# A change to a kernel

A Trainium2 kernel in raw Bass. Each change is traced through the code before it is run; then its result is given, and at the end why.

## The inputs

From the reference program:

~~~python
D_MODEL = 1024
BATCH = 1
SEQ = 256
DEPTH = 2
GRID_W = 64
CTX_LEN = 256
N_EVEN = (DEPTH + 1) // 2
N_ODD = DEPTH // 2
D_FF = 4 * D_MODEL
N_MOD = 6
EPS = 1e-6
F32 = jnp.float32
MLA_HEADS = 8
MLA_NOPE = 64
MLA_ROPE = 32
MLA_V = 64
MLA_QK = MLA_NOPE + MLA_ROPE
MLA_Q_RANK = 3 * D_MODEL // 8
MLA_KV_RANK = D_MODEL // 4
ROPE_THETA = 10000.0
Q_BLOCK = 128
GLA_HEADS = 4
GLA_DK = 64
GLA_DV = 128
GLA_GATE_RANK = 16
GLA_GATE_NORM = 16.0
GLA_CHUNK = 64
GDN_HEADS = 8
GDN_DK = 64
GDN_DV = 128
GDN_CONV = 3
GDN_CHUNK = 64
EVEN_SPLITS = (MLA_Q_RANK, MLA_KV_RANK, MLA_ROPE,
               GLA_HEADS * GLA_DK, GLA_HEADS * GLA_DK, GLA_HEADS * GLA_DV, GLA_HEADS * GLA_DV,
               2 * GLA_GATE_RANK)
EVEN_IN = 2240
MIX_WIDTH = MLA_HEADS * MLA_V + GLA_HEADS * GLA_DV
GDN_QKV = 2 * GDN_HEADS * GDN_DK + GDN_HEADS * GDN_DV
ODD_SPLITS = (GDN_QKV, GDN_HEADS * GDN_DV, 2 * GDN_HEADS, 2 * GDN_HEADS)
ODD_IN = 3104
GDN_WIDTH = GDN_HEADS * GDN_DV
ATT_HEADS = 8
def setup_inputs(seed=0):
    out = dict(first_inputs(seed))
    for name, value in second_inputs(seed + 1).items():
        if name != "x":
            out[name + "_2"] = value
    return out
def setup_inputs(seed=0):
    import zlib
    import numpy as np
    out = dict(_drawn_inputs(seed))
    spreads = {}
    factors = {'mla_q_norm': 8.0,
     'mla_kv_norm': 5.23,
     'gla_gate_bias': 3.865,
     'gla_o_norm': 3.458,
     'gdn_o_norm': 2.942,
     'conv_b_2': 25.657,
     'b_igate_2': 64.0,
     'attn_out_norm_2': 8.026,
     'mlstm_out_norm_2': 14.235}
    for name, (base, spread) in spreads.items():
        noise = np.random.default_rng([zlib.crc32(name.encode()), seed]).standard_normal(out[name].shape)
        drawn = base * np.exp(spread * noise) if base else spread * noise
        out[name] = jnp.asarray(drawn.astype(out[name].dtype))
    for name, factor in factors.items():
        out[name] = (out[name] * factor).astype(out[name].dtype)
    return out
~~~

## The kernel

This version passes the check below. Parts that the changes do not touch are left out, as marked.

~~~python
import math
from contextlib import ExitStack
import numpy as np
import concourse.bass as bass
from concourse import mybir
F32 = mybir.dt.float32
F32R = mybir.dt.float32r
I32 = mybir.dt.int32
U32 = mybir.dt.uint32
ALU = mybir.AluOpType
ACT = mybir.ActivationFunctionType
AX = mybir.AxisListType
ds = bass.ds
P = 128
D = 1024
KD = D // P
TL = 256
TC = 256
TA = TL + TC
EPS = 1e-6
PANEL = 2048
PC = PANEL // KD
# ... lines 23 to 32 left out
FFN = 2816
D_FF = 4096
# ... lines 35 to 40 left out
def small_layout():
    common = [
# ... lines 43 to 47 left out
        ("ffn_pre", 2 * KD), ("ffn_post", 2 * KD),
        ("a_log", 16), ("dt_bias", 16), ("b_ig", 8), ("b_fg", 8),
    ]
    early = [
        ("gla_f", P), ("gla_b", P), ("kpe_swap", P), ("chunk_start", TA),
        ("mla_q", TL), ("mla_qc", 1), ("kr_cos", TL), ("kr_sin", TL), ("gate_up", 4 * P), ("gate_bias", 4),
    ]
    late = [("rot", P), ("lev_f", LEVELS * 64), ("lev_b", LEVELS * 64), ("eye64", 64), ("causal", 2 * TL), ("invf", 1)]
# ... lines 56 to 63 left out
def panel_plan():
# ... lines 65 to 67 left out
    mlp = [PANEL] * (2 * D_FF // PC)
    ffn = [PANEL] * (3 * FFN // PC)
    return [first + mlp, delta + mlp, hybrid + ffn, hybrid + ffn]
PLANS = panel_plan()
PLAN = sum(PLANS, [])
def shape_constants():
# ... lines 74 to 84 left out
    c["chunk_start"] = np.broadcast_to((np.arange(TA) % CH != 0)[None, :], (P, TA))
# ... lines 86 to 122 left out
    c["causal"] = np.concatenate([np.where(s <= j + t * P, 0.0, NEG) for t in range(2)], axis=1)
# ... lines 124 to 128 left out
def layout_small(x):
# ... lines 130 to 136 left out
    gate = np.zeros((64, 2, 256), np.float32)
    gate[32:48, 0] = x["gla_gate_up"][0, 0]
    gate[48:64, 1] = x["gla_gate_up"][0, 1]
    put("gate_up", gate.reshape(64, 512))
    put("gate_bias", columns(x["gla_gate_bias"][0]))
    for name, key in (("ada_b", "ada_b"), ("b_mod", "b_mod_2"), ("norm1", "norm1_w"), ("norm2", "norm2_w"),
# ... lines 143 to 147 left out
                      ("ffn_post", "ffn_norm_post_2")):
# ... lines 149 to 163 left out
def down_panels(w):
    n = w.shape[0] // PC
    return list(w.reshape(n, 2, P, D).transpose(0, 2, 1, 3).reshape(n, P, PANEL))
def layout_panels(x):
# ... lines 168 to 171 left out
    feat = np.concatenate([cq, ckv, np.zeros((D, 32), np.float32), glow, kpe, kpe, gq, gk, gg], axis=1)
# ... lines 173 to 182 left out
    def mlp(w1, w2):
# ... lines 184 to 188 left out
    out += mlp(x["mlp_w1"][0], x["mlp_w2"][0])
    w = x["gdn_w_in"][0]
    ab = w[:, 3072:].reshape(D, 4, GDN_HEADS)[:, :, GDN_ORDER].reshape(KD, P, 32)
    out += tall(w[:, 2048:3072]) + [padded(ab.transpose(1, 0, 2).reshape(P, 256))]
    out += tall(w[:, 1024:2048]) + tall(w[:, :1024])
    out += tall(x["gdn_w_out"][0]) + mlp(x["mlp_w1"][1], x["mlp_w2"][1])
    for l in range(2):
# ... lines 196 to 198 left out
        out += tall(np.concatenate([cq, ka, qm, km, om, ki, ki, np.zeros((D, P), np.float32)], axis=1))
        out += tall(va) + tall(vm)
        small = np.concatenate([wi, im, fm, np.zeros((D, 16), np.float32)], axis=1)
# ... lines 202 to 204 left out
        gate = tall(x["w_gate_up_2"][l][:, :FFN])
        up = tall(x["w_gate_up_2"][l][:, FFN:])
        downs = down_panels(x["w_down_2"][l])
        out += [gate[0], up[0]]
        for n in range(len(downs)):
            out += gate[n + 1:n + 2] + up[n + 1:n + 2] + [downs[n]]
    assert len(out) == len(PLAN), (len(out), len(PLAN))
    return np.stack(out)
def layout_rows(x):
    return np.concatenate([w.T.reshape(N_MOD, P, D) for w in (*x["ada_w"], *x["w_mod_2"])])
def layout_conditions(x):
    c = np.stack([x["c"][0], x["c_ctx"].reshape(D), x["c_2"][0]])
    return np.ascontiguousarray(np.broadcast_to(c, (P, 3, D)))
# ... lines 218 to 225 left out
class Program:
    def __init__(self, nc, ctx, panels, rows, conditions, small, xin, pos, out):
# ... lines 228 to 233 left out
        self.wh = self.sb("w_high", [P, 2, PANEL], F32R)
        self.wl = self.sb("w_low", [P, 2, PANEL], F32R)
        assert nc.sbuf_base - self.split_at == 4 * PANEL * 4
        self.cst = self.sb("constants", [P, SMALL_CHIP])
        self.xT = self.sb("x_features", [P, KD, TA])
        self.mod1 = [self.sb(f"mod1_{l}", [P, N_MOD, 2]) for l in range(2)]
        self.mod2 = [self.sb(f"mod2_{l}", [P, N_MOD, 1]) for l in range(2)]
        self.ps = ctx.enter_context(nc.psum_tensor("banks", [P, 8, 512], F32))
# ... lines 242 to 247 left out
        self.slots = self.sb("mod_rows", [P, ROWS, D])
        self.cond = [self.sb(f"silu_condition_{v}", [P, D]) for v in range(2)]
# ... lines 250 to 262 left out
    def c(self, name):
        _, at, width = SMALL[name]
        return self.cst[:, at:at + width]
    def take(self, count, sem, per_panel, first=0):
        ms = list(range(self.m, self.m + count))
        self.m += count
        for j, m in enumerate(ms):
            self.ends[m] = (sem, first + per_panel * (j + 1))
        return ms
    def landed_count(self, m):
        return 16 * (m // RAW + 1)
    def in_loop(self, value, m, q):
        if q is None:
            return value(m)
        return q * (value(m + PER_LOOP) - value(m)) + value(m)
    def split_act(self, act, m, q=None):
# ... lines 279 to 282 left out
            act.wait_ge(sem, self.in_loop(lambda x: self.ends[x][1], m - 2, q))
        self.nc.scalar.activation(self.wh[:, m % 2, 0:width], self.raw[:, slot, 0:width],
                                  ACT.Copy).then_inc(self.w_high, 1)
    def split_dve(self, dve, m, q=None):
        slot, width = m % RAW, PLAN[m]
        dve.wait_ge(self.w_high, self.in_loop(lambda x: x + 1, m, q))
        self.nc.vector.tensor_tensor(self.wl[:, m % 2, 0:width], self.raw[:, slot, 0:width],
                                     self.wh[:, m % 2, 0:width].bitcast(F32),
                                     ALU.subtract).then_inc(self.w_split, 1)
    def split_upto(self, which, eng, m):
        while self.split_next[which] <= m:
            (self.split_act if which == "act" else self.split_dve)(eng, self.split_next[which])
            self.split_next[which] += 1
    def presplit(self, count=2):
        @self.block.scalar
        def _(act):
            self.split_upto("act", act, self.m + count - 1)
        @self.block.vector
        def _(dve):
# ... lines 302 to 314 stand in the diff
        @self.block.sync
        def _(sp):
            n = self.streamed
            while n < RAW:
                sp.dma_start(self.raw[:, n, :], self.panels[n, :, :]).then_inc(self.landed[n], 16)
                n += 1
            turns = (total - n) // RAW
            with sp.Fori(0, turns) as q:
                for s in range(n, n + RAW):
                    sp.wait_ge(self.w_split, q * RAW + (s - RAW + 1))
                    sp.dma_start(self.raw[:, s % RAW, :],
                                 self.panels[ds(q * RAW + s, 1), :, :].rearrange("a p n -> p (a n)")
                                 ).then_inc(self.landed[s % RAW], 16)
            for n in range(n + turns * RAW, total):
                sp.wait_ge(self.w_split, n - RAW + 1)
                sp.dma_start(self.raw[:, n % RAW, :], self.panels[n, :, :]).then_inc(self.landed[n % RAW], 16)
        self.streamed = total
    def silu(self, name, source, cond):
        landed, ready = self.sem(f"{name}_landed"), self.sem(f"{name}_ready")
# ... lines 334 to 342 left out
    def first_modulation(self, name, ready, mod, bias, scope):
        nc, groups = self.nc, FIRST // GROUP
        buf = self.sb(f"{name}_rows", [P, FIRST, D], ctx=scope)
        junk = self.sb(f"{name}_junk", [P, 2, D], ctx=scope)
# ... lines 347 to 369 left out
    def beside_modulation(self, name, layer, first, count, per_panel, ready, mod, bias):
# ... lines 371 to 380 left out
        def step(which, eng, p):
            if which != "dve":
                return
            if p == 0:
                for w in ready:
                    eng.wait_ge(*w)
            for i in range(p * per_panel, min((p + 1) * per_panel, count)):
                eng.wait_ge(landed[i % ROWS], 16 * (i // ROWS + 1))
                for v in range(2):
                    if i or v:
                        eng.wait_ge(done, 2 * i + v)
                    nc.vector.scalar_tensor_tensor(
                        self.slots[:, i % ROWS, :] if v else self.scratch[:], self.slots[:, i % ROWS, :], 1.0,
                        self.cond[v][:], ALU.mult, ALU.mult,
                        accum_out=mod[:, first + i, v:v + 1]).then_inc(done, 1)
                if i == count - 1:
                    eng.wait_ge(done, 2 * count)
                    part = mod[:, first:first + count, :]
                    nc.vector.tensor_tensor(part, part, spread(bias[:, first:first + count], 2, 2),
                                            ALU.add).then_inc(out, 1)
        return step, [(out, 1)]
    def modulation(self, name, layer, first, count, ready, nv, mod, bias):
# ... lines 403 to 405 left out
        halvings = D.bit_length() - 1
        sums = nv * (halvings + 1)
        steps = sums + 2
        @self.block.gpsimd
        def _(pool):
# ... lines 411 to 415 left out
            def block(q, s, target, again):
# ... lines 417 to 423 left out
                for n in range(1, halvings + 1):
                    half = D >> n
# ... lines 426 to 430 left out
                wait(sums)
# ... lines 432 to 452 left out
    def rstd(self, tmp, name, src, src_ready, groups, n, dim, matrix, bank=0, squares=None,
# ... lines 454 to 457 left out
        if squares is None:
            squares = self.sb(f"{name}_squares", [P, nb, n], ctx=tmp)
        r = self.sb(f"{name}_rstd", [P, g, n], ctx=tmp)
        root = self.sb(f"{name}_root", [P, g, n], ctx=tmp)
        sq_ready, summed, root_ready, ready = (
            self.sem(f"{name}_{s}") for s in ("squares_ready", "summed", "root_ready", "rstd_ready"))
        nbanks = (g + per_bank - 1) // per_bank
        sums = self.ps[:, bank:bank + nbanks, :].rearrange("p b n -> p (b n)")[:, 0:g * n]\
            .rearrange("p (g n) -> p g n", n=n)
        @self.block.scalar
        def _(act):
            for b in range(nb):
# ... lines 470 to 475 left out
                nc.scalar.activation(squares[:, b, :], src[:, b, :], ACT.Square).then_inc(sq_ready, 1)
            act.wait_ge(summed, 1)
            first = ACT.Sqrt if g == 1 else ACT.Ln
            nc.scalar.activation(root[:], sums, first, bias=self.c("eps"), scale=1.0 / dim).then_inc(root_ready, 1)
# ... lines 480 to 483 left out
        def _(pe):
            for i, blocks in enumerate(groups):
                for b in blocks:
                    pe.wait_ge(sq_ready, b + 1)
                    last = nc.tensor.matmul(sums[:, i, :], matrix, squares[:, b, :],
# ... lines 489 to 491 left out
        def _(dve):
            if meanwhile is not None:
# ... lines 494 to 497 left out
        return r, squares, [(ready, 1)]
    def split_blocks(self, name, a, a_ready, high, low, counts=None):
        nc = self.nc
        nb = a.shape[1]
        h_ready, ready = self.sem(f"{name}_high_ready"), self.sem(f"{name}_split_ready")
        @self.block.scalar
        def _(act):
            for k in range(nb):
                act.wait_ge(a_ready, k + 1 if counts is None else counts[k])
# ... lines 507 to 514 left out
    def norm_modulate(self, name, weight, mod, nv, shift, scale, n, high, low, ready, bank=0, work=None,
# ... lines 516 to 518 left out
        with ExitStack() as tmp:
            x = self.xT[:, :, 0:n]
            gain = self.sb(f"{name}_gain", [P, KD, nv], ctx=tmp)
            scaled, normed, high_ready, split = (self.sem(f"{name}_{s}") for s in (
                "scaled", "normed", "high_ready", "split_ready"))
            half = n // nv
            part = lambda buf, k, v: buf[:, k, v * half:(v + 1) * half]
            t = (scaled_x if scaled_x is not None else self.sb(f"{name}_scaled_x", [P, KD, n], ctx=tmp))
            def scale_x(dve, _):
                for w in ready(0) if callable(ready) else ready:
                    dve.wait_ge(*w)
                self.dve_chain.then(dve, nc.vector.scalar_tensor_tensor(
                    gain[:], mod[:, scale:scale + KD, 0:nv], 1.0, spread(weight, 2, nv), ALU.add, ALU.mult))
                for k in range(KD):
# ... lines 533 to 535 left out
                    for v in range(nv):
                        last = nc.vector.tensor_scalar(part(t, k, v), part(x, k, v), gain[:, k, v:v + 1],
                                                       None, ALU.mult)
                    last.then_inc(scaled, 1)
            r, _, r_ready = self.rstd(tmp, name, x, ready, [list(range(KD))], n, D, self.c("ones"), bank, work,
                                      meanwhile=scale_x)
            @self.block.vector
            def _(dve):
                for w in r_ready:
                    dve.wait_ge(*w)
                for step in range(KD + 1):
                    k = step
                    if k < KD:
                        dve.wait_ge(scaled, k + 1)
                        nc.vector.tensor_tensor(t[:, k, :], t[:, k, :], r[:, 0, :],
                                                ALU.mult).then_inc(normed, 1)
                    k = step - 1
# ... lines 553 to 560 left out
            def _(act):
                for k in range(KD):
                    act.wait_ge(normed, k + 1)
# ... lines 564 to 568 left out
    def linear(self, name, panels, per_panel, nblocks, product, evac, x_ready, engines=("dve", "act"),
# ... lines 570 to 573 left out
        ms = self.take(panels, done, per_panel)
# ... lines 575 to 591 left out
        def take_out(which, eng):
            for w in after:
                eng.wait_ge(*w)
            for p, m in enumerate(ms):
                self.split_upto(which, eng, min(m + 1, ms[-1]))
                if beside is not None:
# ... lines 598 to 609 left out
    def features(self, high, low, n, nk, offset):
        def product(q, m, bank):
            return self.product3(bank[:, 0:n],
                                 lambda k: self.wh[:, m % 2, offset(q, k):offset(q, k) + P],
                                 lambda k: self.wl[:, m % 2, offset(q, k):offset(q, k) + P],
                                 lambda k: high[:, k, 0:n], lambda k: low[:, k, 0:n], nk)
        return product
    def tokens(self, high, low, tiles, width, nk):
        def product(q, m, bank):
            t = q % tiles
            return self.product3(bank[:, 0:width],
                                 lambda k: high[:, k, t * P:(t + 1) * P], lambda k: low[:, k, t * P:(t + 1) * P],
                                 lambda k: self.wh[:, m % 2, k * width:(k + 1) * width],
                                 lambda k: self.wl[:, m % 2, k * width:(k + 1) * width], nk)
        return product
    def copy_out(self, target):
        def evac(q, which, eng, bank):
            dst = target(q)
            src = bank[:, 0:dst.shape[-1]]
            if which == "act":
                return self.nc.scalar.activation(dst, src, ACT.Copy)
            return self.nc.vector.tensor_copy(dst, src)
        return evac
    def add_gated(self, mod, gate, nv, n):
        half = n // nv
        def evac(q, which, eng, bank):
            for v in range(nv):
                x = self.xT[:, q, v * half:(v + 1) * half]
                last = self.nc.vector.scalar_tensor_tensor(
                    x, bank[:, v * half:(v + 1) * half], mod[:, gate + q, v:v + 1], x, ALU.mult, ALU.add)
            return last
        return evac
    def feed_forward(self, name, chunks, gated, n, high, low, a_ready, y, y_free):
# ... lines 643 to 648 stand in the diff
        first = self.m
        kinds = [("up", 0, u) for u in range(ups)]
        for c in range(chunks):
            if c + 1 < chunks:
                kinds += [("up", c + 1, u) for u in range(ups)]
            kinds += [("down", c, 0)]
        m_of = {}
        for kind, c, u in kinds:
# ... lines 657 to 663 stand in the diff
        hid = self.sb(f"{name}_hidden", [P, 2, n], ctx=tmp)
        hh = self.sb(f"{name}_hidden_h", [P, per, 2, n], F32R, ctx=tmp)
        hl = self.sb(f"{name}_hidden_l", [P, per, 2, n], F32R, ctx=tmp)
        ps = self.ps
        def pe_up(pe, cs, q=None):
            c = cs if q is None else q * per + cs
            for u in range(ups):
                self.wait_split(pe, m_of["up", cs, u], q)
                m = m_of["up", cs, u]
                if u == 0 and cs >= 1:
                    pe.wait_ge(h_ready, c)
                for b in range(2):
                    if cs == 0 and u == 0 and b == 0:
                        self.operand_wait = lambda k: pe.wait_ge(a_ready[0][0], k + 1)
                    last = self.product3(ps[:, 2 * u + b, 0:n],
                                         lambda k: self.wh[:, m % 2, k * PC + b * P:k * PC + (b + 1) * P],
                                         lambda k: self.wl[:, m % 2, k * PC + b * P:k * PC + (b + 1) * P],
# ... lines 681 to 687 stand in the diff
            pe.wait_ge(hid_ready, c + 1)
            for g in range(4):
                if cs > 0 or g >= 2:
                    pe.wait_ge(y_ready, c * 4 + (g - 1))
                for o in (2 * g, 2 * g + 1):
                    last = self.product3(ps[:, 4 + o % 4, 0:n],
                                         lambda k: self.wh[:, m % 2, k * D + o * P:k * D + (o + 1) * P],
                                         lambda k: self.wl[:, m % 2, k * D + o * P:k * D + (o + 1) * P],
                                         lambda k: hh[:, cs % per, k, :], lambda k: hl[:, cs % per, k, :], 2)
                last.then_inc(down_done, 1)
        def act_up(act, cs, q=None):
            c = cs if q is None else q * per + cs
            if cs >= 1:
                act.wait_ge(h_ready, c)
            act.wait_ge(up_done, c * ups + 1)
            nc.scalar.activation(act_buf[:], ps[:, 0:2, 0:n], ACT.Silu if gated else ACT.Relu).then_inc(r_ready, 1)
        def act_high(act, cs, q=None):
# ... lines 705 to 711 stand in the diff
            dve.wait_ge(r_ready, c + 1)
            dve.wait_ge(up_done, (c + 1) * ups)
            if cs >= 1:
                dve.wait_ge(hid_ready, c)
            if gated:
                ins = nc.vector.tensor_tensor(hid[:], act_buf[:], ps[:, 2:4, 0:n], ALU.mult)
            else:
                ins = nc.vector.scalar_tensor_tensor(hid[:], ps[:, 0:2, 0:n], 0.0, act_buf[:], ALU.max, ALU.mult)
            ins.then_inc(h_ready, 1)
        def dve_low(dve, cs, q=None):
            c = cs if q is None else q * per + cs
            dve.wait_ge(hh_ready, c + 1)
            nc.vector.tensor_tensor(hl[:, cs % per], hid[:], hh[:, cs % per].bitcast(F32),
                                    ALU.subtract).then_inc(hid_ready, 1)
        def dve_add(dve, cs, q=None, groups=range(4)):
            c = cs if q is None else q * per + cs
            for g in groups:
                dve.wait_ge(down_done, c * 4 + (g + 1))
                src, dst = ps[:, 4 + 2 * (g % 2):6 + 2 * (g % 2), 0:n], y[:, 2 * g:2 * g + 2, 0:n]
                if cs == 0:
                    ins = nc.vector.tensor_copy(dst, src)
                else:
                    dve.wait_ge(y_ready, c * 4 + (g - 3))
                    ins = nc.vector.tensor_tensor(dst, src, dst, ALU.add)
                ins.then_inc(y_ready, 1)
        def turn(body, eng):
            for j in range(per):
                body(eng, j, None)
            with eng.Fori(0, (chunks - 1) // per - 1) as q:
                for j in range(per):
                    body(eng, per + j, q)
        assert (chunks - 1) % per == 0
        def split(which, m, q):
            def go(eng):
                (self.split_act if which == "act" else self.split_dve)(eng, m, q)
            return go
        def step(which, up, high_or_low, add):
            def body(eng, cs, q):
                for u in range(1, ups):
                    split(which, m_of["up", cs + 1, u], q)(eng)
                split(which, m_of["down", cs, 0], q)(eng)
                up(eng, cs + 1, q)
                if add:
                    add(eng, cs, q, range(0, 1))
                high_or_low(eng, cs + 1, q)
                if add:
                    add(eng, cs, q, range(1, 2))
                split(which, m_of["down", cs, 0] + 1, q)(eng)
# ... lines 760 to 767 stand in the diff
                pe_down(pe, cs, q)
            turn(body, pe)
            pe_down(pe, chunks - 1)
        @self.block.scalar
        def _(act):
            self.split_upto("act", act, first + ups)
            act_up(act, 0)
            act_high(act, 0)
            turn(step("act", act_up, act_high, None), act)
            self.split_next["act"] = last_m + 1
        @self.block.vector
        def _(dve):
            for w in y_free:
                dve.wait_ge(*w)
# ... lines 782 to 792 stand in the diff
        def _(dve):
            for w in y_ready:
                dve.wait_ge(*w)
            for k in range(KD):
                for v in range(nv):
                    x = self.xT[:, k, v * half:(v + 1) * half]
                    last = nc.vector.scalar_tensor_tensor(
                        x, y[:, k, v * half:(v + 1) * half], mod[:, gate + k, v:v + 1], x, ALU.mult, ALU.add)
                last.then_inc(ready, 1)
        return [(ready, KD)]
def tall_offset(q, k):
    return k * PC + (q % 2) * P
def whole_split(pr, scope, name, a, ready, n):
    nc = pr.nc
    pr.presplit()
    high = pr.sb(f"{name}_h", [P, KD, n], F32R, ctx=scope)
    low = pr.sb(f"{name}_l", [P, KD, n], F32R, ctx=scope)
    h_ready, l_ready = pr.sem(f"{name}_high_ready"), pr.sem(f"{name}_split_ready")
    @pr.block.scalar
# ... lines 812 to 827 left out
def even_mixer(pr, high, low, a_ready, mod, tmp_a, beside):
    nc, ps, c = pr.nc, pr.ps, pr.c
    N = TA
# ... lines 831 to 836 left out
    proj = pr.linear("even_in", 7, 2, 14, pr.features(high, low, N, KD, tall_offset),
                     pr.copy_out(target), a_ready, beside=beside, rising=True)
# ... lines 839 to 842 left out
    ready = proj + vals
# ... lines 844 to 1008 left out
def mla(pr, pa, y, ready):
    nc, ps, c = pr.nc, pr.ps, pr.c
    N = TA
# ... lines 1012 to 1016 left out
    with ExitStack() as t:
        parts = {}
        for name, blocks, norm in (("cq", (0, 3), "q_norm"), ("ckv", (3, 5), "kv_norm")):
# ... lines 1020 to 1023 left out
            with ExitStack() as t2:
                r, a, r_ready = pr.rstd(t2, name, src, ready, [list(range(nb))], N, nb * P, c("ones"))
                a_ready = pr.sem(f"{name}_normed")
                @pr.block.vector
                def _(dve):
                    for w in r_ready:
                        dve.wait_ge(*w)
                    for k in range(nb):
                        nc.vector.scalar_tensor_tensor(a[:, k, :], src[:, k, :], c(norm)[:, k:k + 1], r[:, 0, :],
                                                       ALU.mult, ALU.mult).then_inc(a_ready, 1)
                parts[name] = (hi, lo, pr.split_blocks(name, a, a_ready, hi, lo))
# ... lines 1035 to 1043 left out
        def _(dve):
            r = slice(64, P)
            nc.vector.tensor_copy(kr[r, TL:TA], pa[r, 5, TL:TA])
# ... lines 1047 to 1054 left out
        pr.after_mla = (k_full, 1)
        def q_out(q, which, eng, bank):
            nc.vector.tensor_tensor(qT[:, q, 0:TL], bank[:, 0:TL], c("mla_q"), ALU.mult)
            return nc.vector.tensor_scalar(qT[:, q, TL:TA], bank[:, TL:TA], c("mla_qc"), None, ALU.mult)
        def k_out(q, which, eng, bank):
            if which == "act":
                return nc.scalar.activation(kT[0:64, q, :], bank[0:64, :], ACT.Copy)
            return nc.vector.tensor_copy(kT[0:64, q, :], bank[0:64, :])
# ... lines 1063 to 1070 left out
        ready = q_ready + k_ready + v_ready + [(k_full, 1)]
    tasks = [(i, h) for i in range(4) for h in range(MLA_HEADS)]
    with ExitStack() as t:
        att = pr.sb("mla_att", [P, 4, 512], ctx=t)
        def spec(n):
            i, h = tasks[n]
            lo = 0 if i < 2 else TL
            return dict(q=lambda: qT[:, h, i * P:(i + 1) * P], k=lambda: kT[:, h, lo:TA], keys=TA - lo,
# ... lines 1079 to 1096 left out
def attention(pr, scope, name, ntasks, spec, scale, width, ready, mask=None):
    nc, ps, c = pr.nc, pr.ps, pr.c
# ... lines 1099 to 1179 left out
def odd_mixer(pr, mod, scope, norm_w, ready):
    nc, ps, c = pr.nc, pr.ps, pr.c
    N, H = TA, GDN_HEADS
# ... lines 1183 to 1185 left out
    gate = pr.sb("odd_gate", [P, H, TL], ctx=inner)
# ... lines 1187 to 1194 left out
    high = pr.sb("a1_h", [P, KD, N], F32R, ctx=tmp_a)
    low = pr.sb("a1_l", [P, KD, N], F32R, ctx=tmp_a)
    a_ready = pr.norm_modulate("norm1_1", norm_w, mod, 2, 0, 8, N, high, low, ready, work=pre,
                               scaled_x=v_tok.rearrange("p i (k n) -> p (i k) n", n=N))
    g_ready = pr.linear("odd_g", 4, 2, 8, pr.features(high, low, TL, KD, tall_offset),
                        pr.copy_out(lambda q: gate[:, q, :]), a_ready)
    ab_ready = pr.linear("odd_ab_in", 1, 4, 4, pr.tokens(high, low, 4, 32, KD),
                         pr.copy_out(lambda q: ab[:, q, :]), g_ready)
    def conv_out(first):
        def evac(q, which, eng, bank):
            tap = lambda n: c("gdn_conv")[:, n * 16 + first + q:n * 16 + first + q + 1]
            src = bank[:, 0:N].rearrange("p (s t) -> p s t", s=2)
# ... lines 1207 to 1245 left out
    normed = pr.sem("odd_qk_normed")
    k_turned, kt_ready = pr.sem("odd_k_turned"), pr.sem("odd_k_tokens")
    with ExitStack() as t:
        r, _, r_ready = pr.rstd(t, "odd_k", pre[:, 4:8, :], [(qk_act, 1)], [[0], [1], [2], [3]], N, 1, c("block64"))
        @pr.block.vector
        def _(dve):
            for w in r_ready:
                dve.wait_ge(*w)
            nc.vector.tensor_tensor(kT[:], pre[:, 4:8, :], r[:], ALU.mult).then_inc(normed, 1)
    with ExitStack() as t:
        r, _, r_ready = pr.rstd(t, "odd_q", pre[:, 0:4, 0:TL], [(normed, 1)], [[0], [1], [2], [3]], TL, 1,
                                c("block64"), bank=4)
        @pr.block.vector
        def _(dve):
            for w in r_ready:
                dve.wait_ge(*w)
            nc.vector.scalar_tensor_tensor(qT[:], pre[:, 0:4, 0:TL], GDN_DK ** -0.5, r[:], ALU.mult, ALU.mult)\
                .then_inc(normed, 1)
    @pr.block.tensor
    def _(pe):
        pe.wait_ge(normed, 2)
# ... lines 1267 to 1317 left out
    def _(act):
        act.wait_ge(normed, 2)
# ... lines 1320 to 1356 left out
    S = pr.sb("odd_S", [P, 2, 4, P], ctx=t)
# ... lines 1358 to 1376 left out
    both = lambda d: ps[:, 4 + 2 * d:6 + 2 * d, :].rearrange("p b (s n) -> p (b s) n", n=P)
# ... lines 1378 to 1381 left out
    for u in range(STEPS):
        for n in range(TOP):
            for kind in ("t", "xy") if n else ("t",):
                for a in range(2):
                    for what in kind:
# ... lines 1387 to 1762 left out
    pr.after_rule = (u_done, 2 * STEPS)
    t.close()
    gate_ready, done = pr.sem("odd_gate_ready"), pr.sem("odd_gated")
    with ExitStack() as t:
        @pr.block.scalar
        def _(act):
            nc.scalar.activation(gate[:], gate[:], ACT.Silu).then_inc(gate_ready, 1)
        def gated(dve, _):
            dve.wait_ge(gate_ready, 1)
            dve.wait_ge(o_out, lats)
            ch.then(dve, nc.vector.scalar_tensor_tensor(gate[:], gate[:], c("gdn_o"), y[:], ALU.mult, ALU.mult))
# ... lines 1774 to 1776 left out
        def _(dve):
            for w in r_ready:
                dve.wait_ge(*w)
            for h in range(H):
                nc.vector.tensor_tensor(y[:, h, :], gate[:, h, :], r[:, h, :], ALU.mult).then_inc(done, 1)
    inner.close()
    return y, lambda k: [(done, k + 1)]
def rope_tables(pr, pos_in, cos, sin):
    nc, c, ch = pr.nc, pr.c, pr.dve_chain
    turn = 2.0 * math.pi
    c1 = 6.28125
    c2 = float(np.float32(np.round((turn - c1) * 2.0 ** 20) / 2.0 ** 20))
    c3 = turn - c1 - c2
    magic = 1.5 * 2.0 ** 23
    limit = 3.1415925
    angles_ready, ready = pr.sem("angles_ready"), pr.sem("rope_tables_ready")
    with ExitStack() as t:
        ang = pr.sb("rope_angle", [P, TL], ctx=t)
        k = pr.sb("rope_turns", [P, TL], ctx=t)
        @pr.block.vector
        def _(dve):
            dve.wait_ge(pos_in, 16)
            ch.then(dve, nc.vector.tensor_copy(k[:], pr.pos_sb[:]))
            ch.then(dve, nc.vector.tensor_scalar(ang[:], k[:], c("invf"), None, ALU.mult))
            for dst, quarter in ((sin, 0.0), (cos, 0.25)):
                ch.then(dve, nc.vector.tensor_scalar(k[:], ang[:], 1.0 / turn, quarter, ALU.mult, ALU.add))
                ch.then(dve, nc.vector.tensor_scalar(k[:], k[:], magic, None, ALU.add))
                ch.then(dve, nc.vector.tensor_scalar(k[:], k[:], magic, None, ALU.subtract))
                ch.then(dve, nc.vector.scalar_tensor_tensor(dst[:], k[:], -c1, ang[:], ALU.mult, ALU.add))
                ch.then(dve, nc.vector.scalar_tensor_tensor(dst[:], k[:], -c2, dst[:], ALU.mult, ALU.add))
                ch.then(dve, nc.vector.scalar_tensor_tensor(dst[:], k[:], -c3, dst[:], ALU.mult, ALU.add))
                ch.then(dve, nc.vector.tensor_scalar(dst[:], dst[:], quarter * turn, limit, ALU.add, ALU.min))
                last = nc.vector.tensor_scalar(dst[:], dst[:], -limit, None, ALU.max)
                last.then_inc(angles_ready, 1)
        @pr.block.scalar
        def _(act):
            act.wait_ge(angles_ready, 2)
# ... lines 1814 to 1821 stand in the diff
        @pr.block.vector
        def _(dve):
            nc.vector.tensor_tensor(gain[:], mod[:, gate:gate + KD, 0], weight, ALU.mult)
            for w in r_ready:
# ... lines 1826 to 1836 stand in the diff
    nc, ps, c, ch = pr.nc, pr.ps, pr.c, pr.dve_chain
    N = TL
    CQ, KA, QM, OM, KI = 0, 2, 6, 14, 18
    inner = ExitStack()
    pj = pr.sb("mix_proj", [P, 19, N], ctx=inner)
    vt = pr.sb("mix_v", [P, 2, 512], ctx=inner)
    vm = pr.sb("mix_vm", [P, 2, 512], ctx=inner)
    sm = pr.sb("mix_small", [P, 2, 32], ctx=inner)
    qr = pr.sb("mix_q", [P, 8, N], ctx=inner)
    tmp_a = ExitStack()
    high = pr.sb("mix_a_h", [P, KD, N], F32R, ctx=tmp_a)
    low = pr.sb("mix_a_l", [P, KD, N], F32R, ctx=tmp_a)
    a_ready = pr.norm_modulate("mix_pre", pre_w, mod, 1, 0, 8, N, high, low, ready)
    def in_out(q, which, eng, bank):
        dst, src = pj[:, q, :], bank[:, 0:N]
        if which == "act":
            return nc.scalar.activation(dst, src, ACT.Copy)
        b = q - QM
        tap = lambda n: c("conv_w")[:, l * 32 + n * 8 + b:l * 32 + n * 8 + b + 1]
# ... lines 1856 to 1864 left out
    in_ready = pr.linear("mix_in", 10, 2, 19, pr.features(high, low, N, KD, tall_offset), in_out, a_ready,
# ... lines 1866 to 1873 left out
    with ExitStack() as t:
# ... lines 1875 to 1878 left out
        a_ready = pr.sem("mix_cq_normed")
        @pr.block.vector
        def _(dve):
            for w in r_ready:
                dve.wait_ge(*w)
            for k in range(2):
                nc.vector.scalar_tensor_tensor(a[:, k, :], src[:, k, :], c("q_lat")[:, 2 * l + k:2 * l + k + 1],
                                               r[:, 0, :], ALU.mult, ALU.mult).then_inc(a_ready, 1)
        cq_ready = pr.split_blocks("mix_cq", a, a_ready, hi, lo)
# ... lines 1888 to 1924 left out
    causal = c("causal").rearrange("p (i n) -> p i n", i=2)
    i_done, i_relu, i_added, mask_ready = (pr.sem(f"index_{x}") for x in (
        "products", "relu_out", "added", "mask_ready"))
    with ExitStack() as t2:
# ... lines 1929 to 1953 left out
        def _(dve):
            ch.then(dve, nc.vector.tensor_scalar(w_idx[:], sm[:, :, 0:8], (8 * 64) ** -0.5, None, ALU.mult))
            for n, (i, h) in enumerate(tasks):
# ... lines 1957 to 1960 left out
                nc.vector.scalar_tensor_tensor(score[:, i, 0:w], relu[:, n % 2, 0:w], w_idx[:, i, h:h + 1],
                                               score[:, i, 0:w] if h else causal[:, i, 0:w],
                                               ALU.mult, ALU.add).then_inc(i_added, 1)
            dve.wait_ge(i_added, len(tasks))
            for i in range(2):
# ... lines 1966 to 1973 left out
                nc.vector.scalar_tensor_tensor(amask[:, i, 0:w], work[:, i, 0:w], NEG, causal[:, i, 0:w],
# ... lines 1975 to 1985 left out
    with ExitStack() as t2:
# ... lines 1987 to 1991 left out
        S = pr.sb("ml_scores", [P, 2, 4, N], ctx=t2)
# ... lines 1993 to 2000 left out
        def _(dve):
# ... lines 2002 to 2012 left out
            for i in range(2):
                w = (i + 1) * P
                ch.then(dve, nc.vector.tensor_tensor(W[:, i, :, 0:w], row[:, :, 0:w], spread(causal[:, i, 0:w], 1, 4),
# ... lines 2016 to 2112 left out
    with ExitStack() as t:
        r1, _, r1_ready = pr.rstd(t, "att_norm", y[:, 0:4, :], [(y_out, 2)], one, N, ATT_D, c("block64"))
        r2, _, r2_ready = pr.rstd(t, "ml_norm", y[:, 4:8, :], r1_ready, one, N, ML_D, c("ones"), bank=2)
# ... lines 2116 to 2129 left out
def build(nc, panels, rows, conditions, small, xin, pos, out):
    with ExitStack() as ctx:
        pr = Program(nc, ctx, panels, rows, conditions, small, xin, pos, out)
        const_in, late_in, x_in = (pr.sem(f"{n}_landed") for n in ("constants", "later_constants", "x"))
        ends = [sum(len(p) for p in PLANS[:i + 1]) for i in range(len(PLANS))]
        ada_b = [pr.c("ada_b")[:, l * N_MOD:(l + 1) * N_MOD] for l in range(2)]
        b_mod = [pr.c("b_mod")[:, l * N_MOD:(l + 1) * N_MOD] for l in range(2)]
        norm = lambda name, l: pr.c(name)[:, l * KD:(l + 1) * KD]
        def mixer_out(name, y, ready, mod, nv, n, scope, mod_ready=()):
            with ExitStack() as t:
                high, low, y_split = whole_split(pr, t, name, y[:, :, 0:n], ready, n)
                got = pr.linear(name, 4, 2, 8, pr.features(high, low, n, KD, tall_offset),
                                pr.add_gated(mod, 16, nv, n), y_split, engines=("dve",), after=mod_ready, rising=True)
            scope.close()
            return got
        def mlp(l, mod, nv, n, ready, mod_ready=()):
            with ExitStack() as t:
                y = pr.sb(f"mlp{l}_y", [P, KD, n], ctx=t)
                high = pr.sb(f"mlp{l}_a_h", [P, KD, n], F32R, ctx=t)
# ... lines 2149 to 2155 stand in the diff
            @pr.block.sync
            def _(sp):
                for w in ready:
                    sp.wait_ge(*w)
                sp.dma_start(out, src).then_inc(stored, 16)
                sp.wait_ge(stored, 16)
        pair = ExitStack()
        pr.scratch = pr.sb("mod_scratch", [P, D], ctx=pair)
        def layer0():
            mod = pr.mod1[0]
            silu_ready = pr.silu("c", pr.conditions[:, 0:2, :], pr.cond)
            first = ExitStack()
            load, mod_ready = pr.first_modulation("mod1_0a", silu_ready + [(const_in, 16)], mod, ada_b[0], first)
            @pr.block.sync
            def _(sp):
                load(sp, 0)
                sp.dma_start(pr.cst[:, 0:SMALL_FIRST], small[:, 0:SMALL_FIRST]).then_inc(const_in, 16)
                load(sp, 1)
                sp.dma_start(pr.xT[:], xin).then_inc(x_in, 16)
# ... lines 2175 to 2180 left out
            pr.y = pr.sb("even_y", [P, KD, TA], ctx=ab)
            pr.pa = pr.sb("even_pa", [P, 6, TA], ctx=ab)
            pr.pb_scope = ExitStack()
            pr.pb = pr.sb("even_pb", [P, 8, TA], ctx=pr.pb_scope)
            pr.gv = pr.sb("even_gv", [P, 4, 512], ctx=pr.pb_scope)
            tmp_a = ExitStack()
            high = pr.sb("a0_h", [P, KD, TA], F32R, ctx=tmp_a)
            low = pr.sb("a0_l", [P, KD, TA], F32R, ctx=tmp_a)
            a_ready = pr.norm_modulate("norm1_0", norm("norm1", 0), mod, 2, 0, 8, TA, high, low,
                                       mod_ready + [(x_in, 16)], work=pr.y, scaled_x=pr.pb)
            ready = even_mixer(pr, high, low, a_ready, mod, tmp_a, beside)
# ... lines 2192 to 2195 left out
            ready = mixer_out("even_out", pr.y, ready, mod, 2, TA, ab, rest_ready)
            mlp(0, mod, 2, TA, ready, last_ready)
        def layer1():
            @pr.block.sync
            def _(sp):
                sp.dma_start(pr.cst[:, SMALL_SHARED:SMALL_SHARED + SMALL_W - SMALL_FIRST],
# ... lines 2202 to 2209 left out
            y, ready = odd_mixer(pr, mod, scope, norm("norm1", 1), [(late_in, 16)])
            pr.modulation("mod2_0b", 2, 8, FIRST, sooner + [pr.after_rule], 1, pr.mod2[0], b_mod[0])
            ready = mixer_out("odd_out", y, ready, mod, 1, TL, scope)
            ready = mlp(1, mod, 1, TL, ready, last_ready)
            done = pr.sem("final_normed")
            with ExitStack() as t:
                x = pr.xT[:, :, 0:TL]
                r, a, r_ready = pr.rstd(t, "final", x, lambda k: [(ready[0][0], k + 1)], [list(range(KD))], TL, D, pr.c("ones"))
                @pr.block.vector
                def _(dve):
# ... lines 2220 to 2222 left out
                    nc.vector.tensor_tensor(x, x, spread(norm("final", 0), 2, TL), ALU.mult).then_inc(done, 1)
        def second(l):
# ... lines 2225 to 2231 left out
                pos_in = pr.sem("positions_landed")
                @pr.block.scalar
                def _(act):
                    act.dma_start(pr.pos_sb[:], pos).then_inc(pos_in, 16)
                ready += rope_tables(pr, pos_in, pr.cos, pr.sin)
            with ExitStack() as t:
                out_y = pr.sb("mix_out", [P, KD, TL], ctx=t)
                y = pr.sb("mix_y", [P, KD, TL], ctx=t)
                y_ready = hybrid_mixer(pr, l, mod, y, pr.cos, pr.sin, norm("mix_pre", l), ready)
                high, low, y_split = whole_split(pr, t, "mix_y", y[:], y_ready, TL)
                ready = pr.linear("mix_out", 4, 2, 8, pr.features(high, low, TL, KD, tall_offset),
                                  pr.copy_out(lambda q: out_y[:, q, :]), y_split, rising=True)
                (act_out, _), (dve_out, _) = ready
                added = post_add(pr, "mix_post", out_y[:], lambda k: [(act_out if k % 2 else dve_out, k // 2 + 1)],
                                 mod, 16, norm("mix_post", l), 4)
            with ExitStack() as t:
                y = pr.sb("ffn_y", [P, KD, TL], ctx=t)
                high = pr.sb("ffn_a_h", [P, KD, TL], F32R, ctx=t)
# ... lines 2250 to 2258 stand in the diff
        for layer in layers:
            with nc.cleanup_on_exit():
                with nc.Block() as pr.block:
                    pr.layer_m = pr.m
                    layer()
            pair.close()
            if layer is layer1:
                pr.pos_sb = pr.sb("positions", [P, TL], I32)
                pr.cos, pr.sin = pr.sb("rope_cos", [P, TL]), pr.sb("rope_sin", [P, TL])
def kernel(**inputs):
    from concourse import bacc
    from concourse.bass_utils import run_bass_kernel_spmd
    x = {name: np.asarray(value) for name, value in inputs.items()}
    residual = np.concatenate([x["x"][0], x["ctx"][0]]).reshape(TA, KD, P).transpose(2, 1, 0)
    arrays = {
        "panels": layout_panels(x),
        "rows": layout_rows(x),
        "conditions": layout_conditions(x),
# ... lines 2277 to 2281 left out
    args = [nc.dram_tensor(f"{n}_dram", a.shape, mybir.dt.from_np(a.dtype), kind="ExternalInput").ap()
            for n, a in arrays.items()]
    out = nc.dram_tensor("out_dram", (P, KD, TL), F32, kind="ExternalOutput").ap()
    build(nc, *args, out)
    got = run_bass_kernel_spmd(nc, [{f"{n}_dram": a for n, a in arrays.items()}], core_ids=[0])
    return got.results[0]["out_dram"].transpose(2, 1, 0).reshape(1, TL, D)
~~~

## The check

Each version is built for the chip and then run in the instruction-level simulator with its race detector on. The run must end, and the outputs must be finite and agree with the reference within bounds. A version can fail by a data race, a semaphore race, a deadlock, NaN or inf, wrong values, a read of memory that it has not written, or a refusal by the build. The simulator fills memory that was never written with NaN and refuses most reads of bytes that still belong to an earlier tile.

## Change 1, to the kernel above

~~~diff
--- before.py
+++ after.py
@@ -302,13 +302,13 @@
             self.split_upto("dve", dve, self.m + count - 1)
     def wait_split(self, pe, m, q=None):
         pe.wait_ge(self.w_split, self.in_loop(lambda x: x + 1, m, q))
-    def product3(self, out, sh, sl, mh, ml, nk):
+    def product3(self, out, sh, sl, mh, ml, nk, opens=True, closes=True):
         for k in range(nk):
             if self.operand_wait is not None:
                 self.operand_wait(k)
-            self.nc.tensor.matmul(out, sh(k), ml(k), start=(k == 0), stop=False)
+            self.nc.tensor.matmul(out, sh(k), ml(k), start=(opens and k == 0), stop=False)
             self.nc.tensor.matmul(out, sh(k), mh(k), start=False, stop=False)
-            last = self.nc.tensor.matmul(out, sl(k), mh(k), start=False, stop=(k == nk - 1))
+            last = self.nc.tensor.matmul(out, sl(k), mh(k), start=False, stop=(closes and k == nk - 1))
         return last
     def stream(self, end):
         total = min(end + RAW, len(PLAN))
@@ -643,6 +643,9 @@
         nc = self.nc
         ups = 2 if gated else 1
         per = PER_LOOP // (ups + 1)
+        keep = n <= 256
+        signals = 1 if keep else 4
+        sums = self.ps[:, 4:8, :].rearrange("p b (o n) -> p (b o) n", n=n) if keep else None
         up_done, down_done, r_ready, h_ready, hh_ready, hid_ready, y_ready = (
             self.sem(f"{name}_{s}") for s in ("up_products", "down_products", "activated", "hidden_ready",
                                               "hidden_high", "hidden_split", "added"))
@@ -657,7 +660,7 @@
             if kind == "up":
                 m_of[kind, c, u] = self.take(1, up_done, 1, c * ups + u)[0]
             else:
-                m_of[kind, c, u] = self.take(1, down_done, 4, 4 * c)[0]
+                m_of[kind, c, u] = self.take(1, down_done, signals, signals * c)[0]
         last_m = self.m - 1
         tmp = ExitStack()
         act_buf = self.sb(f"{name}_activated", [P, 2, n], ctx=tmp)
@@ -681,7 +684,25 @@
                                          lambda k: high[:, k, 0:n], lambda k: low[:, k, 0:n], KD)
                     self.operand_wait = None
                 last.then_inc(up_done, 1)
-        def pe_down(pe, cs, q=None):
+        def open_sums(pe):
+            zero, any_rows = self.c("causal")[0:1, TL:TL + P], self.cst[0:1, 0:512]
+            for b in (5, 6, 7, 4):
+                if b == 4:
+                    pe.wait_ge(a_ready[0][0], 1)
+                nc.tensor.matmul(ps[:, b, :], zero, any_rows, start=True, stop=False)
+        def pe_down_kept(pe, cs, q=None):
+            c = cs if q is None else q * per + cs
+            m = m_of["down", cs, 0]
+            self.wait_split(pe, m, q)
+            pe.wait_ge(hid_ready, c + 1)
+            for o in range(KD):
+                last = self.product3(sums[:, o, :],
+                                     lambda k: self.wh[:, m % 2, k * D + o * P:k * D + (o + 1) * P],
+                                     lambda k: self.wl[:, m % 2, k * D + o * P:k * D + (o + 1) * P],
+                                     lambda k: hh[:, cs % per, k, :], lambda k: hl[:, cs % per, k, :], 2,
+                                     opens=False, closes=(cs == chunks - 1 and o % 2 == 1))
+            last.then_inc(down_done, 1)
+        def pe_down_added(pe, cs, q=None):
             c = cs if q is None else q * per + cs
             m = m_of["down", cs, 0]
             self.wait_split(pe, m, q)
@@ -705,7 +726,7 @@
             c = cs if q is None else q * per + cs
             act.wait_ge(h_ready, c + 1)
             if cs >= per:
-                act.wait_ge(down_done, c * 4 + 4 * (1 - per))
+                act.wait_ge(down_done, c * signals + signals * (1 - per))
             nc.scalar.activation(hh[:, cs % per], hid[:], ACT.Copy).then_inc(hh_ready, 1)
         def dve_up(dve, cs, q=None):
             c = cs if q is None else q * per + cs
@@ -760,8 +781,11 @@
                 if add:
                     add(eng, cs, q, range(2, 4))
             return body
+        pe_down = pe_down_kept if keep else pe_down_added
         @self.block.tensor
         def _(pe):
+            if keep:
+                open_sums(pe)
             pe_up(pe, 0)
             def body(pe, cs, q):
                 pe_up(pe, cs + 1, q)
@@ -782,11 +806,14 @@
             self.split_upto("dve", dve, first + ups)
             dve_up(dve, 0)
             dve_low(dve, 0)
-            turn(step("dve", dve_up, dve_low, dve_add), dve)
-            dve_add(dve, chunks - 1)
+            turn(step("dve", dve_up, dve_low, None if keep else dve_add), dve)
+            if not keep:
+                dve_add(dve, chunks - 1)
             self.split_next["dve"] = last_m + 1
         tmp.close()
-        return [(y_ready, 4 * chunks)]
+        if keep:
+            return sums, [(down_done, chunks)]
+        return y, [(y_ready, 4 * chunks)]
     def add_feed_forward(self, name, y, y_ready, mod, gate, nv, n):
         nc, ready, half = self.nc, self.sem(f"{name}_added_to_x"), n // nv
         @self.block.vector
@@ -1814,8 +1841,9 @@
             nc.scalar.activation(sin[:], sin[:], ACT.Sin).then_inc(ready, 1)
             nc.scalar.activation(cos[:], cos[:], ACT.Sin).then_inc(ready, 1)
     return [(ready, 2)]
-def post_add(pr, name, y, y_ready, mod, gate, weight, bank, squares=None):
+def post_add(pr, name, y, y_ready, mod, gate, weight, bank, squares=None, scaled=None):
     nc, ready, normed = pr.nc, pr.sem(f"{name}_added_to_x"), pr.sem(f"{name}_normed")
+    scaled = y if scaled is None else scaled
     with ExitStack() as t:
         r, _, r_ready = pr.rstd(t, name, y, y_ready, [list(range(KD))], TL, D, pr.c("ones"), bank, squares)
         gain = pr.sb(f"{name}_gain", [P, KD], ctx=t)
@@ -1826,11 +1854,12 @@
                 dve.wait_ge(*w)
             for step in range(KD + 1):
                 if step < KD:
-                    nc.vector.tensor_tensor(y[:, step, :], y[:, step, :], r[:, 0, :], ALU.mult).then_inc(normed, 1)
+                    nc.vector.tensor_tensor(scaled[:, step, :], y[:, step, :], r[:, 0, :],
+                                            ALU.mult).then_inc(normed, 1)
                 if step:
                     k, x = step - 1, pr.xT[:, step - 1, 0:TL]
                     dve.wait_ge(normed, step)
-                    nc.vector.scalar_tensor_tensor(x, y[:, k, :], gain[:, k:k + 1], x, ALU.mult,
+                    nc.vector.scalar_tensor_tensor(x, scaled[:, k, :], gain[:, k:k + 1], x, ALU.mult,
                                                    ALU.add).then_inc(ready, 1)
     return [(ready, KD)]
 def hybrid_mixer(pr, l, mod, y, cos, sin, pre_w, ready):
@@ -2149,7 +2178,7 @@
                 low = pr.sb(f"mlp{l}_a_l", [P, KD, n], F32R, ctx=t)
                 a_ready = pr.norm_modulate(f"norm2_{l}", norm("norm2", l), mod, nv, 24, 32, n, high, low,
                                            lambda k: [(ready[0][0], k + 1)], bank=4, scaled_x=y)
-                y_ready = pr.feed_forward(f"mlp{l}", D_FF // 256, False, n, high, low, a_ready, y, [])
+                y, y_ready = pr.feed_forward(f"mlp{l}", D_FF // 256, False, n, high, low, a_ready, y, [])
                 return pr.add_feed_forward(f"mlp{l}", y, y_ready + list(mod_ready), mod, 40, nv, n)
         def store(ready, src):
             stored = pr.sem("out_stored")
@@ -2250,9 +2279,9 @@
                 low = pr.sb("ffn_a_l", [P, KD, TL], F32R, ctx=t)
                 a_ready = pr.norm_modulate("ffn_pre", norm("ffn_pre", l), mod, 1, 24, 32, TL, high, low,
                                            lambda k: [(added[0][0], k + 1)] + rest_ready, bank=4, scaled_x=y)
-                y_ready = pr.feed_forward("ffn", FFN // 256, True, TL, high, low, a_ready, y, [])
-                ready = post_add(pr, "ffn_post", y[:], lambda k: [(y_ready[0][0], y_ready[0][1] - 3 + k // 2)],
-                                 mod, 40, norm("ffn_post", l), 0, pr.xT[:, :, TL:TA])
+                sums, sums_ready = pr.feed_forward("ffn", FFN // 256, True, TL, high, low, a_ready, y, [])
+                ready = post_add(pr, "ffn_post", sums, sums_ready, mod, 40, norm("ffn_post", l), 0,
+                                 pr.xT[:, :, TL:TA], scaled=y)
             if l == 1:
                 store(ready, pr.xT[:, :, 0:TL])
         layers = [layer0, layer1, lambda: second(0), lambda: second(1)]
~~~

### Trace

**Step 1. The hunks.**
- `product3`: gains `opens` and `closes`, both True by default, so other callers keep their flags.
- `feed_forward` head: `keep = n <= 256`, `signals`, and a view `sums` of banks 4 to 7 as eight 256-column blocks.
- `take` for down panels: `down_done` rises by 1 per chunk when kept, else 4.
- `open_sums`, `pe_down_kept`: new PE work on banks 4 to 7.
- `act_high`: the wait is scaled by `signals`.
- Tensor and vector blocks: `open_sums` is called; `dve_add` is dropped when kept. The return value becomes a pair.
- `post_add`: `scaled` receives the product instead of `y`.
- `mlp` and `second`: unpack the pair, and `second` passes PSUM `sums` with `scaled=y`.

**Step 2. Which calls keep?** Layer 0's mlp has n = 512, so `keep` is False: `signals` is 4, `pe_down_added` runs, and y is returned as before. Layer 1's mlp (n = 256, 16 chunks) and both ffn calls (n = 256, 11 chunks) keep. `y_ready` is then an unused semaphore, and no printed wait names it.

**Step 3. Is the opening operand really zero, and written?** `zero` is `causal[0:1, 256:384]`. The second half of causal is `np.where(s <= j + t * P, 0.0, NEG)` with t = 1; row j = 0, s = 0..127 satisfies s <= 128, so all are 0.0. "causal" is in the late list, absent during layer 0, but no layer-0 call keeps. In layer 1 `norm_modulate` waits `(late_in, 16)` before anything that leads to the mlp, so PE is behind it by many semaphores. `cst[0:1, 0:512]` comes from DMAs of a host array; the exact layout lines are left out, but the constants printed are finite, and 0 times finite is 0. Both are SBUF operands on partition 0 with K = 1 and 512 fp32 output columns, one bank. That is legal.

**Step 4. Do the written-bits support `opens=False`?** Each opening matmul has `start=True` over all 128 partitions and 512 columns, leaving zeros with the bits set. The Trainium skill's PSUM page says a `first_mm` matmul clears the whole bank's bits on the quadrants it writes, so two groups open at once in the same bank and quadrant must not both use it. Here blocks o = 0 and 1 share bank 4, 2 and 3 bank 5, and so on. Every later matmul there has start = (False and ...) = False, so both halves accumulate. Up products open only banks 0 to 3 (`2 * u + b`). No other `start` falls in banks 4 to 7 between the opening and the last read.

**Step 5. Are the closing flags harmful?** `closes` is True only for cs = chunks - 1 with o odd. cs = 15 (mlp) or 10 (ffn) is reached by the final `pe_down(pe, chunks - 1)`. Loop bodies stop below: if PER_LOOP were 6, per would be 3 or 2 and cs at most 5 or 3. Each bank's final matmul is its odd block, so it ends the bank's group. The even half has no stop of its own, but the same page gives `last_mm` no observable effect on hardware. How the build views that half is not printed.

**Step 6. May banks 5, 6 and 7 be opened with no wait?** Their last users are the `odd_out` or `mix_out` evacuations. Before `open_sums`, PE has run the norm's `rstd`, whose matmuls do `pe.wait_ge(sq_ready, b + 1)` up to 8. The square of block 7 waits `(ready[0][0], 8)`, the eighth DVE evacuation in layer 1. In ffn it waits `added` at 8, behind `mix_post`, whose squares waited on all act and dve evacuations. So every reader has finished. Bank 4 holds the norm's own sum, read by ACT into `root`; `pe.wait_ge(a_ready[0][0], 1)` is beyond the root, the reciprocal and the first normalised block. Nothing in that chain needs a later PE instruction, so no cycle forms.

**Step 7. The new counts.** Chunk c's `pe_down_kept` makes `down_done` c + 1. `take(1, down_done, 1, c)` stores `ends` = c + 1. In the loop, `in_loop` adds per for each turn, matching per chunks. `act_high` at c >= per waits c + 1 - per: with per = 3, c = 3 waits 1 (chunk 0, same hh slot), c = 15 waits 13 (chunk 12). `hl` follows `hh_ready`, thus the same wait. The increment sits on the last matmul of o = 7, and matmuls complete in program order, so it covers all eight.

**Step 8. Do removed DVE adds leave a missing wait?** PE formerly waited `y_ready` to reuse banks; now it only adds, so none is needed. The weight buffers are guarded by `ends` as before. What of memory released by `tmp.close()`? `post_add` allocates r (1 KiB), root (1 KiB), then gain, at bytes 2048 on: this would lie in `hid`. The gain write stands before `post_add`'s own `r_ready` waits, and `dve_add`'s final `down_done` wait is gone. Could it reach `hid` early? DVE's `rstd` block is issued earlier on that queue, since `rstd` is called first. With g = 1 the ACT side stops at `Sqrt`, so r comes from the vector block, whose body is mostly left out, and it needs the root. The root follows `summed`, all squares, and `down_done` = 11, hence `hid_ready`. PE, ACT and DVE are all done with the region.

**Step 9. Readers of `sums`.** ACT `Square` reads PSUM blocks and writes `pr.xT[:, :, TL:TA]`, after `sums_ready`, a list like those other `rstd` callers pass. The norm sum uses bank 0, whose last up readers precede `hid_ready`. DVE then does `tensor_tensor(scaled, sums, r)`: one PSUM input, output y in SBUF, after `r_ready`, so no ACT square is still in the same bank. `scalar_tensor_tensor` reads `scaled` after `normed`. y's earlier contents, the norm's scaled x, have no readers left, and its scope is still open.

In layer 1, `add_feed_forward` reads `sums` as its only PSUM tensor and x from SBUF after (down_done, 16). The final `rstd` waits for its increments and uses bank 0; its buffers reuse y and high only after PE finished.

**Step 10. Values.** The sum over chunks is the same fp32 sum of the same products, formed in PSUM, starting from exact zero.

**Step 11. Weighing.** No fault was found. The riskiest new access is the opening of banks 5 to 7 without a wait, closed by `pe.wait_ge(sq_ready, b + 1)` in the preceding norm; next is the gain write over `hid`, closed by the `rstd` vector block ahead of it. What remains is the unprinted treatment of the unstopped half bank. The forecast is a pass.

Verdict before the run: it passes the check (chance of passing: 87 in 100).

### Result

The version passed the check. It also gave the right result on a Trainium2 chip.

## Why change 1 passed

A near version failed with a data race:

~~~text
PsumBankConflict: PSUM bank conflict (core 0): Activation READ(banks) and the earlier PE WRITE(banks) both use PSUM bank 4, partitions 0-31, and nothing orders them: the earlier instruction is PE instruction #6434 and engine Activation is only synchronized with PE instructions through #6433.
Prior Instruction I-11450 :  PE Matmult out=[dt.float32@banks_set+2048:[[4096, 128], [1, 512]]] in=[dt.float32@constants_set:[[3321, 1], [1, 512]], dt.float32@constants_set+2356:[[3321, 1], [1, 128]]] start_tensor_calc=True stop_tensor_calc=False tile_size=(32, 128) tile_position=(0, 0) 
[cut]
~~~

From that version to this one:

~~~diff
--- before.py
+++ after.py
@@ -687,5 +687,7 @@
         def open_sums(pe):
             zero, any_rows = self.c("causal")[0:1, TL:TL + P], self.cst[0:1, 0:512]
-            for b in range(4, 8):
+            for b in (5, 6, 7, 4):
+                if b == 4:
+                    pe.wait_ge(a_ready[0][0], 1)
                 nc.tensor.matmul(ps[:, b, :], zero, any_rows, start=True, stop=False)
         def pe_down_kept(pe, cs, q=None):
@@ -699,5 +701,5 @@
                                      lambda k: self.wl[:, m % 2, k * D + o * P:k * D + (o + 1) * P],
                                      lambda k: hh[:, cs % per, k, :], lambda k: hl[:, cs % per, k, :], 2,
-                                     opens=False, closes=(cs == chunks - 1))
+                                     opens=False, closes=(cs == chunks - 1 and o % 2 == 1))
             last.then_inc(down_done, 1)
         def pe_down_added(pe, cs, q=None):
~~~

The easiest break is `open_sums` in bank 4. `norm_modulate` is called there with `bank=4`, so its sum sits in bank 4. ACT reads it in `nc.scalar.activation(root[:], sums, first, ...)` after `act.wait_ge(summed, 1)`. That wait orders ACT behind the PE sum, but nothing in it orders a later PE write behind the ACT read.

The near version opened banks in the order `range(4, 8)` with no wait. Its message shows the pair: a PE Matmult to `banks_set+2048`, which is bank 4 (4 × 512), and an Activation read. ACT is synchronized with PE only through #6433, while the opening is #6434. That #6433 is the norm's last sum matmul is likely, not printed.

Here the order is `(5, 6, 7, 4)` and `pe.wait_ge(a_ready[0][0], 1)` stands before bank 4. The first operand block comes after the DVE waits on `r_ready`, hence after ACT has read the sum. The reciprocal's own lines, and those that raise and return `a_ready`, are left out.

The deciding rule is in the message and the Trainium skill's PSUM page: two engines on one bank and quadrant must be ordered. Also needed is that in banks 4 to 7 the opening alone carries `start=True`: two blocks share each bank, and every later product there has `opens=False`, so no start clears the other block's bits. The `closes` difference does not explain the race.

The trace in hindsight. The forecast was right. Step 6 decided it: it found the norm's sum in bank 4 and the wait that covers it.

False: step 2, "no printed wait names it": `y_ready` is waited on in `pe_down_added` and `dve_add`, though neither runs when kept. Step 10, "the same fp32 sum": before, each chunk was summed and then added by DVE; now its products are accumulated one by one, so the rounding order differs. Misweighed rather than false is step 11, "The riskiest new access is the opening of banks 5 to 7": the near version's race was in bank 4.

Step 5's PER_LOOP, step 6's last users of banks 5 to 7 and step 8's reciprocal rested on left-out lines. The pass settles step 5's doubt for the build: the even half without its own stop is accepted.

To carry over. When a change adds a PE write that opens a PSUM bank early, check each bank for a read by another engine still pending from the preceding step, such as a norm's sum, and find the wait that puts the write after it.
